# A change to a kernel

A Trainium2 kernel in raw Bass. Each change is traced through the code before it is run; then its result is given, and at the end why.

## The inputs

From the reference program:

~~~python
D_MODEL = 2048
BATCH = 1
SEQ = 256
DEPTH = 1
DEC_BATCH = 8
DEC_SEQ = 4
PAST_LEN = 1024
PAGE_SIZE = 128
ATTN_WIDTH = D_MODEL // 2
SSM_WIDTH = D_MODEL - ATTN_WIDTH
HEAD_DIM = 64
N_HEADS = ATTN_WIDTH // HEAD_DIM
N_KV_HEADS = 4
Q_PER_KV = N_HEADS // N_KV_HEADS
KV_WIDTH = N_KV_HEADS * HEAD_DIM
WINDOW = 128
BLOCK = 128
SSM_GROUP = 16
N_SSM_GROUPS = SSM_WIDTH // SSM_GROUP
STATE_DIM = 64
D_FF = 4 * D_MODEL
PROJ_WIDTH = ATTN_WIDTH + 2 * KV_WIDTH + SSM_WIDTH
EPS = 1e-6
NEG_INF = -1e30
DT_MIN = 1e-3
DT_MAX = 1e-1
kernel_name = 'hymba_swa_sink_s5_step'
_drawn_inputs = setup_inputs
def setup_inputs(seed: int = 0) -> dict:
    key = jax.random.key(seed)
    ks = jax.random.split(key, 32)
    f32 = jnp.float32
    nrm = lambda k, shape, s: jax.random.normal(k, shape, f32) * s
    gain = lambda k, shape: 1.0 + 0.05 * jax.random.normal(k, shape, f32)
    L = DEPTH
    G, P, H = N_SSM_GROUPS, STATE_DIM, SSM_GROUP
    a_im_base = math.pi * jnp.arange(P, dtype=f32)
    return {
        'x_prompt': nrm(ks[0], (BATCH, SEQ, D_MODEL), 1.0),
        'x_sample': nrm(ks[1], (DEC_BATCH, DEC_SEQ, D_MODEL), 1.0),
        'cache_k': nrm(ks[2], (L, DEC_BATCH, WINDOW, N_KV_HEADS, HEAD_DIM), 1.0),
        'cache_v': nrm(ks[3], (L, DEC_BATCH, WINDOW, N_KV_HEADS, HEAD_DIM), 1.0),
        'state_ssm_re': nrm(ks[4], (L, DEC_BATCH, G, P), 0.3),
        'state_ssm_im': nrm(ks[5], (L, DEC_BATCH, G, P), 0.3),
        'attn_norm_g': gain(ks[6], (L, D_MODEL)),
        'w_in': nrm(ks[7], (L, D_MODEL, PROJ_WIDTH), D_MODEL ** -0.5),
        'q_norm_g': gain(ks[8], (L, HEAD_DIM)),
        'k_norm_g': gain(ks[9], (L, HEAD_DIM)),
        'attn_sinks': nrm(ks[10], (L, N_HEADS), 1.0),
        'ssm_A_re': -0.5 + 0.01 * jax.random.normal(ks[11], (L, G, P), f32),
        'ssm_A_im': a_im_base + 0.01 * jax.random.normal(ks[12], (L, G, P), f32),
        'ssm_log_dt': jax.random.uniform(ks[13], (L, G), f32, math.log(DT_MIN), math.log(DT_MAX)),
        'ssm_B_re': nrm(ks[14], (L, G, P, H), (2 * H) ** -0.5),
        'ssm_B_im': nrm(ks[15], (L, G, P, H), (2 * H) ** -0.5),
        'ssm_C_re': nrm(ks[16], (L, G, H, P), (2 * P) ** -0.5),
        'ssm_C_im': nrm(ks[17], (L, G, H, P), (2 * P) ** -0.5),
        'ssm_D': nrm(ks[18], (L, SSM_WIDTH), 1.0),
        'w_glu': nrm(ks[19], (L, SSM_WIDTH, SSM_WIDTH), SSM_WIDTH ** -0.5),
        'b_glu': nrm(ks[20], (L, SSM_WIDTH), 0.01),
        'attn_out_g': gain(ks[21], (L, ATTN_WIDTH)),
        'ssm_out_g': gain(ks[22], (L, SSM_WIDTH)),
        'w_out': nrm(ks[23], (L, D_MODEL, D_MODEL), D_MODEL ** -0.5),
        'mlp_norm_g': gain(ks[24], (L, D_MODEL)),
        'w_mlp_up': nrm(ks[25], (L, D_MODEL, D_FF), D_MODEL ** -0.5),
        'w_mlp_down': nrm(ks[26], (L, D_FF, D_MODEL), D_FF ** -0.5),
    }
def setup_inputs(seed=0):
    import zlib
    import numpy as np
    out = dict(_drawn_inputs(seed))
    spreads = {}
    factors = {'q_norm_g': 2.949, 'ssm_A_re': 18.937, 'b_glu': 24.761}
    for name, (base, spread) in spreads.items():
        noise = np.random.default_rng([zlib.crc32(name.encode()), seed]).standard_normal(out[name].shape)
        drawn = base * np.exp(spread * noise) if base else spread * noise
        out[name] = __import__('jax').numpy.asarray(drawn.astype(out[name].dtype))
    for name, factor in factors.items():
        out[name] = (out[name] * factor).astype(out[name].dtype)
    return out
~~~

## The kernel

This version passes the check below. Parts that the changes do not touch are left out, as marked.

~~~python
from contextlib import ExitStack
import concourse.bass as bass
import numpy as np
from concourse import mybir
F32 = mybir.dt.float32
F32R = mybir.dt.float32r
ALU = mybir.AluOpType
ACT = mybir.ActivationFunctionType
AX = mybir.AxisListType
D_MODEL, SEQ, DEC_BATCH, DEC_SEQ = 2048, 256, 8, 4
ATTN_WIDTH = SSM_WIDTH = D_MODEL // 2
HEAD_DIM, N_KV_HEADS, Q_PER_KV, WINDOW = 64, 4, 4, 128
N_HEADS = N_KV_HEADS * Q_PER_KV
# ... lines 14 to 18 left out
P = 128
SAMPLE = DEC_BATCH * DEC_SEQ
TOK = SEQ + SAMPLE
KT = D_MODEL // P
# ... lines 23 to 25 left out
NCHUNK = SEQ // CHUNK
MASKED = -1e30
STEP_K, STEP_N = 2, 512
STEP_COLS = STEP_K * STEP_N
OUTS = STEP_N // P
SLOTS = 4
GROUP_STEPS = KT // STEP_K
HALF_STEPS = GROUP_STEPS // 2
S_U0, S_KV, S_U1, S_Q0, S_Q1 = 0, 8, 16, 24, 32
S_WA = 40
S_GLU = S_WA + 4 * HALF_STEPS
S_WS = S_GLU + 2 * HALF_STEPS
S_MLP = S_WS + 4 * HALF_STEPS
N_BLOCKS = 4
BLOCK_STEPS = 8 * GROUP_STEPS
# ... lines 41 to 53 stand in the diff
UNIT = {name: i for i, (name, _) in enumerate(UNITS)}
N_UNITS = len(UNITS)
STEPS_AT_END = {"g_u0": S_KV, "g_kv": S_U1, "g_u1": S_Q0, "g_q0": S_Q1, "g_q1": S_WA}
for _g in range(4):
    STEPS_AT_END[f"wa{_g}"] = S_WA + HALF_STEPS * (_g + 1)
    STEPS_AT_END[f"ws{_g}"] = S_WS + HALF_STEPS * (_g + 1)
    STEPS_AT_END[f"up{_g}"] = S_MLP + GROUP_STEPS * (_g + 1)
    if _g < 2:
        STEPS_AT_END[f"glu{_g}"] = S_GLU + HALF_STEPS * (_g + 1)
def steps_at_end(unit):
    if unit < N_UNITS:
        return STEPS_AT_END.get(UNITS[unit][0])
    return S_MLP + GROUP_STEPS * (4 + unit - N_UNITS + 1)
def small_units(unit):
    return sum(name not in STEPS_AT_END and name != "none" for name, _ in UNITS[:unit + 1])
def evacuations(unit):
    return sum(n for _, n in UNITS[unit % 2:unit + 1:2]) + len(
        range(N_UNITS + (unit - N_UNITS) % 2, unit + 1, 2))
SMALL = {}
def _small_columns():
    at = 0
    for name, width in (("g_in", KT), ("g_mlp", KT), ("g_attn", QT), ("g_ssm", QT), ("d_skip", QT),
                        ("b_glu", QT), ("g_q", 1), ("g_k", 1), ("sink_rows", 2),
                        ("sinks", N_HEADS), ("a_re", PAIRS), ("a_im", PAIRS), ("log_dt", PAIRS),
                        ("h0", 2 * PAIRS * DEC_BATCH), ("eps", 1)):
        SMALL[name] = slice(at, at + width)
        at += width
    return at
N_SMALL = _small_columns()
CONST = {"ident": slice(0, 128), "ones": slice(128, 256), "head_mean": slice(256, 384),
# ... lines 84 to 90 stand in the diff
    with ctx:
        place = [16512]
        def sb(name, cols, dt=F32, at=None):
            if at is None:
                at = place[0]
# ... lines 96 to 101 left out
        w_raw, _ = sb("w_raw", SLOTS * STEP_COLS)
        w_hi, _ = sb("w_hi", SLOTS * STEP_COLS, F32R)
        w_lo, _ = sb("w_lo", SLOTS * STEP_COLS, F32R)
        h_t, _ = sb("h_t", KT * TOK)
# ... lines 106 to 109 left out
        kv_t, _ = sb("kv_t", T4)
        v_tok, _ = sb("v_tok", 3 * KV_WIDTH)
        c_w, at_c = sb("c_w", 2 * PAIRS * 32)
        b_w, at_bw = sb("b_w", 2 * QT * P)
        powers, _ = sb("powers", 3 * PAIRS * CHUNK)
        t_1, at_t1 = sb("t_1", 2 * 16 * CHUNK)
        t_2, _ = sb("t_2", 2 * 16 * CHUNK)
        sq, at_sq = sb("sq", T4)
        au, _ = sb("au", T4)
        small, _ = sb("small", N_SMALL)
        const, _ = sb("const", N_CONST)
        r_b, _ = sb("r_b", TOK)
        ssq, _ = sb("ssq", TOK)
        stat, _ = sb("stat", 49)
        last_0, _ = sb("last_0", 2 * 16 * 9)
        x_g, _ = sb("x_g", KT * TOK, at=at_b)
        x_sq, _ = sb("x_sq", KT * TOK, at=at_b + 4 * KT * TOK)
        b_nat, _ = sb("b_nat", 2 * 1024, at=at_q)
        b_bar, _ = sb("b_bar", 2 * 1024, at=at_c)
        states, _ = sb("states", 2 * 16 * TOK, at=at_b)
        v_cache, _ = sb("v_cache", DEC_BATCH * KV_WIDTH, at=at_bw)
        a_hi_end = at_a + 4 * QT * 2 * TOK
        k_cache, _ = sb("k_cache", 2 * DEC_BATCH * WINDOW, at=at_a)
        s_samp, _ = sb("s_samp", 4 * 160, at=at_a + 8192)
        pt_samp, _ = sb("pt_samp", 512, at=at_a + 8192 + 2560)
        pt_new, _ = sb("pt_new", 512, at=at_a + 8192 + 2560 + 2048)
        at_bias = at_a + 8192 + 2560 + 2048 + 2048
        sample_bias, _ = sb("sample_bias", 4 * SAMPLE_KEYS, at=at_bias)
        samp_o, _ = sb("samp_o", 2 * P, at=at_bias + 2560)
        q_blk, _ = sb("q_blk", 2 * DEC_BATCH * 32, at=a_hi_end + 6144 + 6144)
        disc, _ = sb("disc", 14 * PAIRS, at=at_sq)
        ssq_part, _ = sb("ssq_part", TOK, at=at_t1)
        last_1, _ = sb("last_1", 2 * 16 * 9, at=at_bw)
        s_head, _ = sb("s_head", 4 * 384, at=a_hi_end)
        pt_head, _ = sb("pt_head", 2 * 4 * 384, at=a_hi_end + 6144)
        t_b, _ = sb("t_b", 2 * T4, at=at_q)
        s_relu, _ = sb("s_relu", 2 * T4, at=at_u)
        psum = ctx.enter_context(nc.psum_tensor("psum", [P, 8, 512], F32))
# ... lines 148 to 153 left out
        a4 = mov_a[:, :].rearrange("p (k h t) -> p k h t", h=2, t=TOK)
        b4 = mov_b[:, :].rearrange("p (k h t) -> p k h t", h=2, t=TOK)
# ... lines 156 to 168 left out
        sq3 = sq[:, :].rearrange("p (k t) -> p k t", t=TOK)
        au3 = au[:, :].rearrange("p (k t) -> p k t", t=TOK)
        st4 = states[:, :].rearrange("p (r j t) -> p r j t", r=2, t=TOK)
# ... lines 172 to 181 left out
        so3 = samp_o[:, :].rearrange("p (g c) -> p g c", g=2)
# ... lines 183 to 190 left out
        def gain(name, tiles, width=TOK):
            at = SMALL[name]
            return small[:, at.start + tiles.start:at.start + tiles.stop].unsqueeze(2) \
                .to_broadcast([P, tiles.stop - tiles.start, width])
        def over_tiles(ap, n):
            return ap.unsqueeze(1).to_broadcast([P, n, TOK])
        def banks(unit, n=OUTS, cols=TOK):
            b = 4 * (unit % 2)
            return psum[:, b:b + n, 0:cols]
# ... lines 200 to 212 left out
        psum_full = sem("psum_full")
        evacuated = [sem("evacuated_even"), sem("evacuated_odd")]
# ... lines 215 to 232 left out
        q_ready = sem("q_ready")
# ... lines 234 to 239 left out
        mix_raw = sem("mix_raw")
        mix_squared = sem("mix_squared")
        mix_gained = sem("mix_gained")
        mix_hi = sem("mix_hi")
        mix_lo = sem("mix_lo")
        mix_summed = sem("mix_summed")
# ... lines 246 to 258 left out
        last_copied = sem("last_copied")
        q_blk_zero = sem("q_blk_zero")
        block = ctx.enter_context(nc.Block())
        def unit_free(pe, unit, past=0):
            if unit >= 2:
                pe.wait_ge(evacuated[unit % 2], past * 4 + evacuations(unit - 2))
        def unit_full(eng, unit, past=0):
            steps = steps_at_end(unit)
            if steps is None:
                eng.wait_ge(psum_full, small_units(unit))
            else:
                eng.wait_ge(step_used, past * BLOCK_STEPS + steps)
        def unit_read(eng, unit, past=0):
            eng.wait_ge(evacuated[unit % 2], past * 4 + evacuations(unit))
        @block.sync
        def _(sp):
# ... lines 275 to 305 left out
            sp.dma_start(outs["vc"][:, :, :], ins["vc"][:, DEC_SEQ:WINDOW, :]).then_inc(stored, 16)
# ... lines 307 to 314 left out
            for half, kept in enumerate((last_0, last_1)):
                sp.wait_ge(last_copied, half + 1)
# ... lines 317 to 323 left out
        def _(act):
            def hi_part(n, past=0):
                act.wait_ge(raw_loaded[n % SLOTS], past * (16 * BLOCK_STEPS // SLOTS) + (n // SLOTS + 1) * 16)
                if n >= SLOTS:
                    act.wait_ge(step_used, past * BLOCK_STEPS + n - SLOTS + 1)
                nc.scalar.activation(hi3[:, n % SLOTS, :], raw3[:, n % SLOTS, :], ACT.Copy) \
                    .then_inc(hi_split, 1)
            def hi_parts(steps, past=0):
                for n in steps:
                    hi_part(n, past)
# ... lines 334 to 339 left out
            for k in range(4):
                act.wait_ge(x_gained, k + 1)
                nc.scalar.activation(a4[:, 4 * k:4 * k + 4, 0, :], xg3[:, 4 * k:4 * k + 4, :], ACT.Copy) \
                    .then_inc(x_hi, 1)
                hi_part(k)
            nc.scalar.activation(x_sq[:, :], h_t[:, :], ACT.Square).then_inc(x_squared, 1)
            def root(unit, mean):
                unit_full(act, unit)
                nc.scalar.activation(r_b[:, :], banks(unit, 1)[:, 0, :], ACT.Sqrt, bias=eps, scale=mean) \
                    .then_inc(evacuated[unit % 2], 1)
            hi_parts(range(4, 10))
            root(UNIT["rms_x"], 1.0 / D_MODEL)
            u = UNIT["b_turn"]
# ... lines 353 to 361 stand in the diff
                                         banks(u).rearrange("p (j r) t -> p j r t", r=2), ACT.Copy) \
# ... lines 363 to 372 stand in the diff
            act.wait_ge(c_loaded, 16)
            nc.scalar.mul(c4[:, 1, :, :], c4[:, 1, :, :], -1.0).then_inc(c_ready, 1)
            def head_scale(unit, dst, n):
                unit_full(act, unit)
                nc.scalar.activation(dst, banks(unit, n), ACT.Ln, bias=eps).then_inc(evacuated[unit % 2], 1)
            u = UNIT["kv_aux"]
            head_scale(u, sq3[:, 0:2, :], 2)
            b0 = 4 * (u % 2)
            nc.scalar.activation(v_tok[:, 0:512], psum[:, b0 + 2, 0:512], ACT.Copy).then_inc(evacuated[u % 2], 1)
            nc.scalar.activation(v_tok[0:SAMPLE, 512:768], psum[0:SAMPLE, b0 + 3, 0:256], ACT.Copy) \
                .then_inc(evacuated[u % 2], 1)
            unit_read(act, u)
            nc.scalar.activation(sq3[:, 0:2, :], sq3[:, 0:2, :], ACT.Exp, scale=-0.5).then_inc(rsqrt_ready, 1)
            hi_parts(range(28, 36))
            unit_read(act, UNIT["g_q0"])
            act.wait_ge(k_ready, 1)
            nc.scalar.activation(sq3, q3[:, 0:4, :], ACT.Square).then_inc(squared, 1)
            hi_parts(range(36, 40))
            head_scale(UNIT["qn0"], sq3, 4)
            unit_read(act, UNIT["qn0"])
            nc.scalar.activation(sq3, sq3, ACT.Exp, scale=-0.5).then_inc(rsqrt_ready, 1)
            hi_parts(range(40, 44))
            unit_read(act, UNIT["g_q1"])
            nc.scalar.activation(au3, q3[:, 4:8, :], ACT.Square).then_inc(squared, 1)
            head_scale(UNIT["qn1"], au3, 4)
            unit_read(act, UNIT["qn1"])
            nc.scalar.activation(au3, au3, ACT.Exp, scale=-0.5).then_inc(rsqrt_ready, 1)
            def exps(i):
# ... lines 401 to 407 left out
                for blk, cols in ((0, slice(0, 128)), (1, slice(128, 384))):
# ... lines 409 to 413 left out
            def soft_scale(n_softmax):
                act.wait_ge(sum_inverted, n_softmax + 1)
                if n_softmax == 1:
                    for b in range(4):
                        scaled = nc.scalar.activation(ss3[:, b, :], ss3[:, b, :], ACT.Copy,
                                                      scale=stat[:, 40 + b:41 + b])
                    scaled.then_inc(probs_ready, 1)
                    return
                for blk, cols in ((0, slice(0, 128)), (1, slice(128, 384))):
                    for b in range(4):
                        at = 16 + 4 * blk + b
                        scaled = nc.scalar.activation(sh3[:, b, cols], sh3[:, b, cols], ACT.Copy,
                                                      scale=stat[:, at:at + 1])
                scaled.then_inc(probs_ready, 1)
            def pt_out(i):
                u = UNIT[f"pt{i}"]
                unit_full(act, u)
                if i >= 2 and i % 2 == 0:
# ... lines 432 to 441 stand in the diff
                    act.wait_ge(last_copied, 2)
# ... lines 443 to 478 stand in the diff
            unit_read(act, UNIT["y0"])
            nc.scalar.activation(u3[:, 0:4, :], u3[:, 0:4, :], ACT.Gelu_apprx_tanh).then_inc(gelu_ready, 1)
            hi_parts(range(56, 60))
            unit_read(act, UNIT["y1"])
            nc.scalar.activation(u3[:, 4:8, :], u3[:, 4:8, :], ACT.Gelu_apprx_tanh).then_inc(gelu_ready, 1)
            for m in range(2):
                act.wait_ge(gelu_ready, m + 1)
                nc.scalar.activation(a4[:, 8 + 4 * m:12 + 4 * m, 0, :], u3[:, 4 * m:4 * m + 4, :], ACT.Copy) \
                    .then_inc(g_hi, 1)
            for m in range(2):
                hi_parts(range(60 + 4 * m, 64 + 4 * m))
                u = UNIT[f"glu{m}"]
                unit_full(act, u)
                if m == 0:
                    act.wait_ge(added, 4)
                for o in range(4):
                    at = SMALL["b_glu"].start + 4 * m + o
# ... lines 496 to 502 stand in the diff
                act.wait_ge(added, 4 + g + 1)
                act.wait_ge(h_summed, g) if g else act.wait_ge(mix_summed, 4)
                nc.scalar.activation(sq3, h3[:, 4 * g:4 * g + 4, :], ACT.Square).then_inc(h_squared, 1)
                act.wait_ge(h_gained, g + 1)
                nc.scalar.activation(a4[:, 4 * g:4 * g + 4, 0, :], au3, ACT.Copy).then_inc(h_hi, 1)
            for g in range(4):
                if g:
                    hi_parts(range(68 + 4 * g, 72 + 4 * g))
                h_parts(g)
            def mlp_hi(group, past=0, last=False):
                n = S_MLP + GROUP_STEPS * group + SLOTS
                hi_parts(range(n, n + GROUP_STEPS - (SLOTS if last else 0)), past)
            def relu_part(g, past=0, before=0):
                act.wait_ge(hid_ready, past * 4 + (before + g + 1))
                nc.scalar.activation(b4[:, 4 * g:4 * g + 4, 0, :], sr4[:, g % 2, :, :], ACT.Copy) \
# ... lines 518 to 532 left out
        def _(dve):
# ... lines 534 to 549 left out
            def tt(out, x, y, op):
                return nc.vector.tensor_tensor(out, x, y, op)
# ... lines 552 to 596 left out
            tt(ci, ci, inv, ALU.mult).then_inc(disc_ready, 1)
            def gain_x(k):
                dve.wait_ge(x_loaded[k], 16)
                tt(xg3[:, 4 * k:4 * k + 4, :], h3[:, 4 * k:4 * k + 4, :], gain("g_in", slice(4 * k, 4 * k + 4)),
                   ALU.mult).then_inc(x_gained, 1)
            def lo_x(k):
                dve.wait_ge(x_hi, k + 1)
                tt(a4[:, 4 * k:4 * k + 4, 1, :], xg3[:, 4 * k:4 * k + 4, :],
                   a4[:, 4 * k:4 * k + 4, 0, :].bitcast(F32), ALU.subtract).then_inc(x_lo, 1)
# ... lines 606 to 620 left out
            def project_out(name, dst):
                u = UNIT[name]
                unit_full(dve, u)
                tt(dst, banks(u), over_tiles(r_b[:, :], OUTS), ALU.mult).then_inc(evacuated[u % 2], 1)
            one_over_root(UNIT["rms_x"])
            project_out("g_u0", u3[:, 0:4, :])
            def multiply_add(dst, re, im, src, t1, t2, final=False):
                link(tt(t1, re, src, ALU.mult))
                link(tt(t2, im, src, ALU.mult))
                dve.wait_ge(dve_done, own[0] - 1)
                link(tt(dst, dst, t1, ALU.add))
                linked()
                if final:
                    tt(dst, dst, t2[:, ::-1, :, :], ALU.add).then_inc(scanned, 1)
                    return
                link(tt(dst, dst, t2[:, ::-1, :, :], ALU.add))
                linked()
            a3 = pw4[:, :, :, 0]
            def by_pair(j0, n):
                re = a3[:, 0, j0:j0 + 16].unsqueeze(1).unsqueeze(3).to_broadcast([P, 2, 16, n])
                im = a3[:, 1:3, j0:j0 + 16].unsqueeze(3).to_broadcast([P, 2, 16, n])
                return re, im
            prompt = st4[:, :, :, 0:SEQ].rearrange("p r j (c s) -> p r j c s", s=CHUNK)
            sample = st4[:, :, :, SEQ:TOK].rearrange("p r j (n i) -> p r j n i", i=DEC_SEQ)
            def scan_sample(half):
                re, im = by_pair(16 * half, DEC_BATCH)
                for i in range(DEC_SEQ):
                    src = h0v[:, :, 16 * half:16 * half + 16, :] if i == 0 else sample[:, :, :, :, i - 1]
                    multiply_add(sample[:, :, :, :, i], re, im, src, t1v[:, :, :, 0:DEC_BATCH],
                                 t2v[:, :, :, 0:DEC_BATCH])
            def scan_inside(half, steps):
                re, im = by_pair(16 * half, NCHUNK)
                for s in steps:
                    multiply_add(prompt[:, :, :, :, s], re, im, prompt[:, :, :, :, s - 1], t1v, t2v)
            def scan_across(half, chunks):
                js = slice(16 * half, 16 * half + 16)
                re = pw4[:, 0, js, :].unsqueeze(1).to_broadcast([P, 2, 16, CHUNK])
                im = pw4[:, 1:3, js, :]
# ... lines 659 to 681 stand in the diff
                dve.wait_ge(rsqrt_ready, 2 + m)
                nc.vector.scalar_tensor_tensor(q3[:, 4 * m:4 * m + 4, :], q3[:, 4 * m:4 * m + 4, :],
                                               stat[:, 48:49], buf, ALU.mult, ALU.mult).then_inc(q_ready, 1)
            dve.wait_ge(q_blk_zero, 1)
            dve.wait_ge(q_ready, 2)
            for half in range(2):
                rows = slice(64 * half, 64 * half + 64)
                for g in range(2):
                    src = q3[rows, 4 * g:4 * g + 4, SEQ:TOK].rearrange("p r (n i) -> p n r i", i=DEC_SEQ)
                    dst = qb4[rows, g, :, 16 * half:16 * half + 16].rearrange("p n (r i) -> p n r i", i=DEC_SEQ)
                    copied = nc.vector.tensor_copy(dst, src)
            copied.then_inc(qblk_ready, 1)
            def y_out(half):
                u = UNIT[f"y{half}"]
                unit_full(dve, u)
                for o in range(4):
                    q = 4 * half + o
                    at = SMALL["d_skip"].start + q
                    done = nc.vector.scalar_tensor_tensor(u3[:, q, :], u3[:, q, :], small[:, at:at + 1],
                                                          banks(u)[:, o, :], ALU.mult, ALU.add)
                done.then_inc(evacuated[u % 2], 1)
            delta = const[:, CONST["delta"]]
            def soft_max(i):
                u = UNIT[f"sc{i}"]
                unit_full(dve, u)
                for b in range(4):
                    t, half = 2 * i + b // 2, b % 2
                    head = (2 * (t // 4) + half) * Q_PER_KV + t % 4
                    biased = nc.vector.scalar_tensor_tensor(sh3[:, b, :], delta, SLOPES[head],
                                                            banks(u, 4, 384)[:, b, :], ALU.mult, ALU.add)
                biased.then_inc(evacuated[u % 2], 1)
                unit_read(dve, u)
                link(nc.vector.tensor_reduce(stat[:, 0:4], sh3[:, :, 0:128], AX.X, ALU.max))
                link(nc.vector.tensor_reduce(stat[:, 4:8], sh3[:, :, 128:384], AX.X, ALU.max))
                linked()
                m = stat[:, 0:8].rearrange("p (k b) -> p k b", k=2)
                at = SMALL["sinks"].start + 4 * i
                sink = small[:, at:at + 4].unsqueeze(1).to_broadcast([P, 2, 4])
                link(tt(m, m, sink, ALU.max))
                linked()
                link(nc.vector.tensor_scalar(stat[:, 8:16], stat[:, 0:8], -1.0, None, ALU.mult))
                linked()
                tt(stat[:, 24:32].rearrange("p (k b) -> p k b", k=2), sink,
                   stat[:, 8:16].rearrange("p (k b) -> p k b", k=2), ALU.add).then_inc(max_ready, 1)
            def invert_sum(n_softmax):
                dve.wait_ge(exp_ready, n_softmax)
                link(tt(stat[:, 16:24], stat[:, 16:24], stat[:, 24:32], ALU.add))
                linked()
                nc.vector.reciprocal(stat[:, 16:24], stat[:, 16:24]).then_inc(sum_inverted, 1)
            def sample_max():
                u = UNIT["ssc"]
                unit_full(dve, u)
                dve.wait_ge(bias_loaded, 16)
                bias = sample_bias[:, :].rearrange("p (b s) -> p b s", b=4)
                tt(ss3, banks(u, 4, SAMPLE_KEYS), bias, ALU.add).then_inc(evacuated[u % 2], 1)
                unit_read(dve, u)
                link(nc.vector.tensor_reduce(stat[:, 32:36], ss3, AX.X, ALU.max))
                linked()
                sink = small[:, SMALL["sink_rows"]].unsqueeze(2).to_broadcast([P, 2, 2])
# ... lines 741 to 743 left out
                link(nc.vector.tensor_scalar(stat[:, 36:40], stat[:, 32:36], -1.0, None, ALU.mult))
                linked()
                tt(stat[:, 44:48].rearrange("p (g b) -> p g b", g=2), sink,
                   stat[:, 36:40].rearrange("p (g b) -> p g b", g=2), ALU.add).then_inc(max_ready, 1)
            def invert_sample_sum():
                dve.wait_ge(exp_ready, 2)
# ... lines 750 to 758 stand in the diff
                else:
                    link(nc.vector.tensor_reduce(ssq_part[:, :], sq3.rearrange("p k t -> p t k"), AX.X, ALU.add))
                    linked()
                    tt(ssq[:, :], ssq[:, :], ssq_part[:, :], ALU.add).then_inc(mix_summed, 1)
                    dve.wait_ge(mix_summed, m + 1)
            def mix_lo_part(m, dst, hi):
                dve.wait_ge(mix_hi, m + 1)
                dve.wait_ge(mix_gained, m + 1)
                tt(dst, au3, hi.bitcast(F32), ALU.subtract).then_inc(mix_lo, 1)
            def attention_out(g):
# ... lines 769 to 781 stand in the diff
                for k in range(done[0], min(done[0] + n, 2 * (CHUNK - 1))):
                    if k < CHUNK - 1:
                        scan_inside(1, [k + 1])
                    else:
                        scan_across(1, [k - CHUNK + 2])
                done[0] += n
            soft_max(0)
            sample_max()
# ... lines 790 to 805 stand in the diff
            scan_more(2)
            def scale_out(name, m):
                u = UNIT[name]
                unit_full(dve, u)
                if m >= 2:
                    dve.wait_ge(added, m - 1)
                tt(tb4[:, m % 2, :, :], banks(u), over_tiles(r_b[:, :], OUTS), ALU.mult) \
                    .then_inc(evacuated[u % 2], 1)
            one_over_root(UNIT["rms_a"])
            scale_out("wa0", 0)
            scan_more(4)
            scale_out("wa1", 1)
            scan_more(4)
            scale_out("wa2", 2)
            scan_more(4)
            scale_out("wa3", 3)
            scan_more(30)
            lo_parts(range(56, 60))
            y_out(1)
            for m in range(2):
                dve.wait_ge(g_hi, m + 1)
                tt(a4[:, 8 + 4 * m:12 + 4 * m, 1, :], u3[:, 4 * m:4 * m + 4, :],
                   a4[:, 8 + 4 * m:12 + 4 * m, 0, :].bitcast(F32), ALU.subtract).then_inc(g_lo, 1)
            for m in range(2):
                lo_parts(range(60 + 4 * m, 64 + 4 * m))
# ... lines 831 to 837 stand in the diff
            def residual_out(g):
                scale_out(f"ws{g}", 4 + g)
                dve.wait_ge(added, 4 + g + 1)
                if g == 0:
# ... lines 842 to 844 left out
                tt(au3, h3[:, 4 * g:4 * g + 4, :], gain("g_mlp", slice(4 * g, 4 * g + 4)), ALU.mult) \
                    .then_inc(h_gained, 1)
                dve.wait_ge(h_squared, g + 1)
                if g == 0:
                    unit_full(dve, UNIT["rms_s"])
                    nc.vector.tensor_reduce(ssq[:, :], sq3.rearrange("p k t -> p t k"), AX.X, ALU.add) \
                        .then_inc(h_summed, 1)
                else:
                    link(nc.vector.tensor_reduce(ssq_part[:, :], sq3.rearrange("p k t -> p t k"), AX.X, ALU.add))
# ... lines 854 to 856 left out
                tt(a4[:, 4 * g:4 * g + 4, 1, :], au3, a4[:, 4 * g:4 * g + 4, 0, :].bitcast(F32), ALU.subtract) \
# ... lines 858 to 862 left out
            def mlp_lo(group, past=0, last=False):
                n = S_MLP + GROUP_STEPS * group + SLOTS
                lo_parts(range(n, n + GROUP_STEPS - (SLOTS if last else 0)), past)
            def up_out(unit, g, past=0, split_before=0):
                unit_full(dve, unit, past)
                if g >= 2:
                    dve.wait_ge(hid_lo, past * 4 + (split_before + g - 1))
                nc.vector.tensor_scalar(sr4[:, g % 2, :, :], banks(unit), 0.0, None, ALU.max) \
                    .then_inc(evacuated[unit % 2], 1)
# ... lines 872 to 874 left out
            def down_out(g, past=0):
# ... lines 876 to 878 left out
                tt(tb4[:, g % 2, :, :], banks(unit), over_tiles(r_b[:, :], OUTS), ALU.mult) \
                    .then_inc(evacuated[unit % 2], 1)
# ... lines 881 to 898 left out
        def _(pool):
# ... lines 900 to 905 left out
            def tt(out, x, y, op):
                return nc.gpsimd.tensor_tensor(out, x, y, op)
# ... lines 908 to 948 left out
            def copy_last(half):
# ... lines 950 to 954 left out
                copied.then_inc(last_copied, 1)
# ... lines 956 to 986 left out
        def _(pe):
            def mm(out, lhs_t, rhs, start=True, stop=True):
                return nc.tensor.matmul(out, lhs_t, rhs, start=start, stop=stop)
            def gemm(unit, first_step, n_steps, mov, tile0, past=0, past_units=0, ready=None, part=None):
                part = part or range(n_steps)
                if part.start == 0:
                    unit_free(pe, unit, past_units)
                for i in part:
                    n = first_step + i
                    pe.wait_ge(lo_split[n % SLOTS], past * (BLOCK_STEPS // SLOTS) + (n // SLOTS + 1))
                    for kk in range(STEP_K):
                        k = STEP_K * i + kk
                        if ready:
                            ready(k)
                        for o in range(OUTS):
                            out = banks(unit)[:, o, :]
                            w_h = hi4[:, n % SLOTS, kk, o * P:(o + 1) * P]
                            w_l = lo4[:, n % SLOTS, kk, o * P:(o + 1) * P]
                            x_h, x_l = mov[:, tile0 + k, 0, :], mov[:, tile0 + k, 1, :]
                            mm(out, w_h, x_h, start=k == 0, stop=False)
                            mm(out, w_h, x_l, start=False, stop=False)
                            last_mm = mm(out, w_l, x_h, start=False, stop=k == n_steps * STEP_K - 1)
                    last_mm.then_inc(step_used, 1)
            def parts_ready(signal, before=0):
                def ready(k):
                    if k % 4 == 0:
                        pe.wait_ge(signal, before + k // 4 + 1)
                return ready
            def sum_over_features(unit, signal, count):
# ... lines 1016 to 1025 stand in the diff
                        j = 16 * half + 2 * k + jj
                        rows = slice(32 * (j % 4), 32 * (j % 4) + 32)
                        for r in range(2):
                            done = mm(banks(u)[:, 2 * jj + r, :], bw4[rows, r, j // 4, :], u3[rows, j // 4, :])
                    done.then_inc(psum_full, 1)
            def project_states(half):
# ... lines 1032 to 1035 left out
                for o in range(4):
                    for jj in range(4):
                        j = 16 * half + 4 * o + jj
                        out = psum[32 * jj:32 * jj + 32, 4 * (u % 2) + o, 0:TOK]
                        for r in range(2):
                            done = mm(out, c4[:, r, j, :], st4[:, r, j % 16, :], start=r == 0, stop=r == 1)
                done.then_inc(psum_full, 1)
            def head_means(name, squares, n):
                u = UNIT[name]
                unit_free(pe, u)
                for k in range(n):
                    done = mm(banks(u)[:, k, :], head_mean, squares[:, k, :])
                return done
            def scores(i):
                u = UNIT[f"sc{i}"]
                unit_free(pe, u)
                for b in range(4):
                    t, rows = 2 * i + b // 2, slice(64 * (b % 2), 64 * (b % 2) + 64)
                    out = banks(u, 4, 384)[:, b, :]
# ... lines 1055 to 1057 left out
            def turn_probs(i, n_softmax):
# ... lines 1059 to 1061 left out
                for b in range(4):
                    for k in range(3):
                        cols = slice(128 * k, 128 * k + 128)
                        done = nc.tensor.transpose(banks(u, 4, 384)[:, b, cols], sh3[:, b, cols], ident)
                done.then_inc(psum_full, 1)
            def attend(g):
                u = UNIT[f"pv{g}"]
                unit_free(pe, u)
                unit_read(pe, UNIT[f"pt{2 * g}"])
                unit_read(pe, UNIT[f"pt{2 * g + 1}"])
                for r in range(4):
                    for half in range(2):
                        rows = slice(64 * half, 64 * half + 64)
                        cols = slice(64 * (2 * g + half), 64 * (2 * g + half) + 64)
                        probs = pt4[:, r // 2, 2 * (r % 2) + half, :]
                        out = psum[rows, 4 * (u % 2) + r, 0:SEQ]
# ... lines 1078 to 1081 left out
            gemm(UNIT["g_u0"], S_U0, GROUP_STEPS, a4, 0, ready=parts_ready(x_lo), part=range(6))
            pe.wait_ge(const_loaded, 16)
            sum_over_features(UNIT["rms_x"], x_summed, 1)
            u = UNIT["b_turn"]
            unit_free(pe, u)
            pe.wait_ge(bbar_ready, 1)
            for r in range(2):
                for q in range(QT):
                    turned = nc.tensor.transpose(
                        banks(u, 4, 512)[:, 2 * r + q // 4, (q % 4) * P:(q % 4 + 1) * P],
# ... lines 1092 to 1102 stand in the diff
            b0 = 4 * (UNIT["kv_aux"] % 2)
            for g in range(2):
                for t in range(2):
                    nc.tensor.transpose(psum[:, b0 + 2, t * KV_WIDTH + g * P:t * KV_WIDTH + (g + 1) * P],
                                        kv3[:, 2 + g, t * P:(t + 1) * P], ident)
                turned = nc.tensor.transpose(psum[0:SAMPLE, b0 + 3, g * P:(g + 1) * P],
                                             kv3[:, 2 + g, SEQ:TOK], ident)
            turned.then_inc(psum_full, 1)
            gemm(UNIT["g_q0"], S_Q0, GROUP_STEPS, a4, 0)
            gemm(UNIT["g_q1"], S_Q1, GROUP_STEPS, a4, 0, part=range(4))
            pe.wait_ge(squared, 2)
            head_means("qn0", sq3, 4).then_inc(psum_full, 1)
            gemm(UNIT["g_q1"], S_Q1, GROUP_STEPS, a4, 0, part=range(4, GROUP_STEPS))
            pe.wait_ge(squared, 3)
            head_means("qn1", au3, 4).then_inc(psum_full, 1)
            pe.wait_ge(k_ready, 1)
            pe.wait_ge(q_ready, 1)
            scores(0)
            u = UNIT["ssc"]
            unit_free(pe, u)
            pe.wait_ge(qblk_ready, 1)
            pe.wait_ge(kc_loaded, 16)
            for g in range(2):
                for n in range(DEC_BATCH):
                    out = psum[32 * (n % 4):32 * (n % 4) + 32, 4 * (u % 2) + 2 * g + n // 4, :]
                    mm(out[:, 0:WINDOW], qb4[:, g, n, :], kc4[:, g, n, :])
# ... lines 1129 to 1138 stand in the diff
            for b in range(4):
                nc.tensor.transpose(psum[:, 4 * (u % 2), b * P:(b + 1) * P], ss3[:, b, 0:WINDOW], ident)
                turned = nc.tensor.transpose(psum[0:SAMPLE, 4 * (u % 2) + 1, b * P:(b + 1) * P],
# ... lines 1142 to 1151 stand in the diff
            unit_read(pe, UNIT["spt"])
            pe.wait_ge(vc_loaded, 16)
            for g in range(2):
                for half in range(2):
                    cols = slice(64 * (2 * g + half), 64 * (2 * g + half) + 64)
                    out = psum[64 * half:64 * half + 64, 4 * (u % 2) + g, 0:P]
                    mm(out, v3[0:SAMPLE, 2, cols], ptn[0:SAMPLE, g, :, half, :], stop=False)
                    for n in range(DEC_BATCH):
                        done = mm(out[:, 16 * n:16 * n + 16], vc3[:, n, cols], pts[:, g, n, half, :],
                                  start=False, stop=n == DEC_BATCH - 1)
# ... lines 1162 to 1166 left out
            gemm(UNIT["wa0"], S_WA, HALF_STEPS, a4, 0, ready=parts_ready(mix_lo))
            sum_over_features(UNIT["rms_a"], mix_summed, 2)
            for g in range(1, 4):
                gemm(UNIT[f"wa{g}"], S_WA + HALF_STEPS * g, HALF_STEPS, a4, 0)
            project_states(1)
            gemm(UNIT["glu0"], S_GLU, HALF_STEPS, a4, QT, ready=parts_ready(g_lo))
            gemm(UNIT["glu1"], S_GLU + HALF_STEPS, HALF_STEPS, a4, QT)
            gemm(UNIT["ws0"], S_WS, HALF_STEPS, b4, 0, ready=parts_ready(mix_lo, 2))
            sum_over_features(UNIT["rms_s"], mix_summed, 4)
            for g in range(1, 4):
                gemm(UNIT[f"ws{g}"], S_WS + HALF_STEPS * g, HALF_STEPS, b4, 0)
            for g in range(2):
                gemm(UNIT[f"up{g}"], S_MLP + GROUP_STEPS * g, GROUP_STEPS, a4, 0,
# ... lines 1180 to 1238 left out
    put("g_attn", _tiles(x["attn_out_g"][0][head_order], QT))
    put("g_ssm", _tiles(x["ssm_out_g"][0], QT))
# ... lines 1241 to 1276 left out
    before = np.where(j >= i, -(i + P - j), MASKED)
# ... lines 1278 to 1281 left out
    for n4, half, r, i, g, nb in np.ndindex(4, 2, Q_PER_KV, DEC_SEQ, 2, 2):
# ... lines 1283 to 1312 left out
~~~

## The check

Each version is built for the chip and then run in the instruction-level simulator with its race detector on. The run must end, and the outputs must be finite and agree with the reference within bounds. A version can fail by a data race, a semaphore race, a deadlock, NaN or inf, wrong values, a read of memory that it has not written, or a refusal by the build. The simulator fills memory that was never written with NaN and refuses most reads of bytes that still belong to an earlier tile.

## Change 1, to the kernel above

~~~diff
--- before.py
+++ after.py
@@ -41,13 +41,13 @@
 N_STEPS = S_MLP + N_BLOCKS * BLOCK_STEPS
 POOL_SPLITS = range(12, S_WA + 16)
 UNITS = (
-    [("g_u0", 1), ("rms_x", 1), ("none", 0), ("b_turn", 1), ("g_kv", 1), ("bu0_0", 1)]
-    + [x for k in range(1, 8) for x in (("none", 0), (f"bu0_{k}", 1))]
-    + [("g_u1", 1), ("kv_aux", 3), ("g_q0", 1), ("g_q1", 1), ("qn0", 1), ("qn1", 1),
-       ("sc0", 1), ("ssc", 1), ("y0", 1), ("bu1_0", 1), ("bu1_1", 1), ("pt0", 1), ("sc1", 1),
-       ("bu1_2", 1), ("bu1_3", 1), ("spt", 2), ("pt1", 1), ("bu1_4", 1), ("bu1_5", 1),
-       ("sc2", 1), ("bu1_6", 1), ("bu1_7", 1), ("pv0", 1), ("spv", 1), ("pt2", 1), ("sc3", 1), ("pt3", 1),
-       ("pv1", 1), ("wa0", 1), ("rms_a", 1), ("wa1", 1), ("wa2", 1), ("wa3", 1), ("y1", 1),
+    [("g_u0", 1), ("rms_x", 1), ("none", 0), ("b_turn", 1)]
+    + [(f"bu0_{k}", 1) for k in range(8)]
+    + [("g_kv", 1), ("g_u1", 1), ("kv_aux", 3), ("g_q0", 1), ("none", 0), ("g_q1", 1), ("qn0", 1),
+       ("qn1", 1), ("sc0", 1), ("ssc", 1), ("y0", 1)]
+    + [(f"bu1_{k}", 1) for k in range(8)]
+    + [("pt0", 1), ("sc1", 1), ("spt", 2), ("pt1", 1), ("sc2", 1), ("pv0", 2), ("spv", 1), ("pt2", 1),
+       ("sc3", 1), ("pt3", 1), ("none", 0), ("pv1", 2), ("wa0", 1), ("rms_a", 1), ("wa1", 1), ("wa2", 1), ("wa3", 1), ("y1", 1),
        ("glu0", 1), ("glu1", 1), ("ws0", 1), ("rms_s", 1), ("ws1", 1), ("ws2", 1), ("ws3", 1),
        ("up0", 1), ("up1", 1), ("rms_h", 1), ("up2", 1), ("up3", 1)]
 )
@@ -84,7 +84,7 @@
          "delta": slice(384, 768)}
 N_CONST = 768
 SAMPLE_KEYS = WINDOW + SAMPLE
-ACROSS_BEFORE_Q1 = 11
+ACROSS_BEFORE_Q1 = 16
 SLOPES = [2.0 ** (-8.0 * (h + 1) / N_HEADS) for h in range(N_HEADS)]
 def build_program(nc, ins, outs):
     ctx = ExitStack()
@@ -353,9 +353,9 @@
             unit_full(act, u)
             nc.scalar.activation(b_w[:, :].rearrange("p (b n) -> p b n", b=4), banks(u, 4, 512), ACT.Copy) \
                 .then_inc(evacuated[u % 2], 1)
-            hi_parts(range(10, 14))
-            def bu_out(half, ks):
-                for k in ks:
+            hi_parts(range(10, 12))
+            def bu_out(half):
+                for k in range(0, 8, 2):
                     u = UNIT[f"bu{half}_{k}"]
                     unit_full(act, u)
                     nc.scalar.activation(st4[:, :, 2 * k:2 * k + 2, :].rearrange("p r j t -> p j r t"),
@@ -363,10 +363,8 @@
                         .then_inc(evacuated[u % 2], 1)
             act.wait_ge(powers_ready, 1)
             act.wait_ge(x_summed, 1)
-            for k in range(6):
-                bu_out(0, [k])
-                hi_part(14 + k)
-            bu_out(0, [6, 7])
+            bu_out(0)
+            hi_parts(range(12, 20))
             unit_read(act, UNIT["g_kv"])
             nc.scalar.activation(sq3[:, 0:2, :], kv3[:, 0:2, :], ACT.Square).then_inc(squared, 1)
             hi_parts(range(20, 28))
@@ -432,10 +430,21 @@
                     unit_full(act, UNIT["pv0"])
                 nc.scalar.activation(pt4[:, i % 2, :, :], banks(u, 4, 384), ACT.Copy) \
                     .then_inc(evacuated[u % 2], 1)
-            def mix_parts(m, dst):
-                act.wait_ge(mix_raw, m + 1)
-                if m:
-                    act.wait_ge(mix_summed, m)
+            def attention_squares(g):
+                u = UNIT[f"pv{g}"]
+                unit_full(act, u)
+                act.wait_ge(mix_summed, g) if g else act.wait_ge(q_ready, 1)
+                nc.scalar.activation(sq3[:, :, 0:SEQ], banks(u, 4, SEQ), ACT.Square).then_inc(evacuated[u % 2], 1)
+                unit_read(act, UNIT["spv"])
+                nc.scalar.activation(sq3[:, :, SEQ:TOK].rearrange("p r (n i) -> p r n i", i=DEC_SEQ),
+                                     so3[:, g, :].rearrange("p (n r i) -> p r n i", r=Q_PER_KV, i=DEC_SEQ),
+                                     ACT.Square).then_inc(mix_squared, 1)
+            def attention_hi(g):
+                act.wait_ge(mix_gained, g + 1)
+                nc.scalar.activation(a4[:, 4 * g:4 * g + 4, 0, :], au3, ACT.Copy).then_inc(mix_hi, 1)
+            def ssm_parts(m, dst):
+                act.wait_ge(mix_raw, m - 1)
+                act.wait_ge(mix_summed, m)
                 nc.scalar.activation(sq3, au3, ACT.Square).then_inc(mix_squared, 1)
                 act.wait_ge(mix_gained, m + 1)
                 if m == 2:
@@ -443,36 +452,35 @@
                 nc.scalar.activation(dst, au3, ACT.Copy).then_inc(mix_hi, 1)
             exps(0)
             exps(1)
+            unit_full(act, UNIT["y0"])
+            act.wait_ge(last_copied, 1)
+            bu_out(1)
             soft_scale(0)
             soft_scale(1)
-            unit_full(act, UNIT["y0"])
-            act.wait_ge(last_copied, 1)
-            bu_out(1, range(0, 2))
             pt_out(0)
             exps(2)
-            bu_out(1, range(2, 4))
-            soft_scale(2)
             u = UNIT["spt"]
             unit_full(act, u)
             b0 = 4 * (u % 2)
             nc.scalar.activation(pt_samp[:, :], psum[:, b0, 0:512], ACT.Copy).then_inc(evacuated[u % 2], 1)
             nc.scalar.activation(pt_new[0:SAMPLE, :], psum[0:SAMPLE, b0 + 1, 0:512], ACT.Copy) \
                 .then_inc(evacuated[u % 2], 1)
+            soft_scale(2)
             pt_out(1)
-            bu_out(1, range(4, 6))
             exps(3)
-            bu_out(1, range(6, 8))
-            soft_scale(3)
             u = UNIT["spv"]
             unit_full(act, u)
             nc.scalar.activation(so3, psum[:, 4 * (u % 2):4 * (u % 2) + 2, 0:P], ACT.Copy) \
                 .then_inc(evacuated[u % 2], 1)
-            mix_parts(0, a4[:, 0:4, 0, :])
+            attention_squares(0)
+            soft_scale(3)
+            attention_hi(0)
             pt_out(2)
             exps(4)
             soft_scale(4)
             pt_out(3)
-            mix_parts(1, a4[:, 4:8, 0, :])
+            attention_squares(1)
+            attention_hi(1)
             hi_parts(range(44, 48))
             root(UNIT["rms_a"], 1.0 / ATTN_WIDTH)
             hi_parts(range(48, 56))
@@ -496,7 +504,7 @@
                     gate = nc.scalar.activation(tb4[:, m, o, :], banks(u)[:, o, :], ACT.Sigmoid,
                                                 bias=small[:, at:at + 1])
                 gate.then_inc(evacuated[u % 2], 1)
-                mix_parts(2 + m, b4[:, 4 * m:4 * m + 4, 0, :])
+                ssm_parts(2 + m, b4[:, 4 * m:4 * m + 4, 0, :])
             hi_parts(range(68, 72))
             root(UNIT["rms_s"], 1.0 / SSM_WIDTH)
             def h_parts(g):
@@ -659,23 +667,32 @@
                 for c in chunks:
                     carry = prompt[:, :, :, c - 1, CHUNK - 1].unsqueeze(3).to_broadcast([P, 2, 16, CHUNK])
                     multiply_add(prompt[:, :, :, c, :], re, im, carry, t1v, t2v, final=c == NCHUNK - 1)
+            def bu_out(half):
+                for k in range(1, 8, 2):
+                    u = UNIT[f"bu{half}_{k}"]
+                    unit_full(dve, u)
+                    nc.vector.tensor_copy(st4[:, :, 2 * k:2 * k + 2, :].rearrange("p r j t -> p j r t"),
+                                          banks(u).rearrange("p (j r) t -> p j r t", r=2)) \
+                        .then_inc(evacuated[u % 2], 1)
             def states_there(half):
                 unit_read(dve, UNIT[f"bu{half}_6"])
                 unit_read(dve, UNIT[f"bu{half}_7"])
             dve.wait_ge(powers_ready, 1)
+            bu_out(0)
             states_there(0)
+            scan_sample(0)
+            scan_inside(0, range(1, 6))
             project_out("g_kv", kv3)
-            scan_sample(0)
-            scan_inside(0, range(1, 10))
+            scan_inside(0, range(6, 14))
             project_out("g_u1", u3[:, 4:8, :])
             dve.wait_ge(rsqrt_ready, 1)
             nc.vector.scalar_tensor_tensor(kv3[:, 0:2, :], kv3[:, 0:2, :], small[:, SMALL["g_k"]],
                                            sq3[:, 0:2, :], ALU.mult, ALU.mult).then_inc(k_ready, 1)
             link(nc.vector.tensor_scalar(stat[:, 48:49], small[:, SMALL["g_q"]], HEAD_DIM ** -0.5, None, ALU.mult))
-            scan_inside(0, range(10, 16))
-            scan_across(0, range(1, 4))
+            scan_inside(0, range(14, 16))
+            scan_across(0, range(1, 8))
             project_out("g_q0", q3[:, 0:4, :])
-            scan_across(0, range(4, ACROSS_BEFORE_Q1))
+            scan_across(0, range(8, ACROSS_BEFORE_Q1))
             project_out("g_q1", q3[:, 4:8, :])
             scan_across(0, range(ACROSS_BEFORE_Q1, CHUNK))
             for m, buf in ((0, sq3), (1, au3)):
@@ -750,9 +767,8 @@
                 link(tt(stat[:, 40:44], stat[:, 40:44], stat[:, 44:48], ALU.add))
                 linked()
                 nc.vector.reciprocal(stat[:, 40:44], stat[:, 40:44]).then_inc(sum_inverted, 1)
-            def mix_gain(m, name):
+            def mix_sum(m):
                 dve.wait_ge(mix_squared, m + 1)
-                tt(au3, au3, gain(name, slice(4 * (m % 2), 4 * (m % 2) + 4)), ALU.mult).then_inc(mix_gained, 1)
                 if m % 2 == 0:
                     nc.vector.tensor_reduce(ssq[:, :], sq3.rearrange("p k t -> p t k"), AX.X, ALU.add) \
                         .then_inc(mix_summed, 1)
@@ -769,13 +785,15 @@
                 u = UNIT[f"pv{g}"]
                 if g:
                     dve.wait_ge(mix_lo, g)
-                unit_full(dve, u)
-                nc.vector.tensor_copy(au3[:, :, 0:SEQ], banks(u, 4, SEQ)).then_inc(evacuated[u % 2], 1)
+                dve.wait_ge(evacuated[u % 2], evacuations(u) - 1)
+                tt(au3[:, :, 0:SEQ], banks(u, 4, SEQ), gain("g_attn", slice(4 * g, 4 * g + 4), SEQ), ALU.mult) \
+                    .then_inc(evacuated[u % 2], 1)
                 unit_read(dve, UNIT["spv"])
-                nc.vector.tensor_copy(au3[:, :, SEQ:TOK].rearrange("p r (n i) -> p r n i", i=DEC_SEQ),
-                                      so3[:, g, :].rearrange("p (n r i) -> p r n i", r=Q_PER_KV, i=DEC_SEQ)) \
-                    .then_inc(mix_raw, 1)
-                mix_gain(g, "g_attn")
+                tt(au3[:, :, SEQ:TOK].rearrange("p r (n i) -> p r n i", i=DEC_SEQ),
+                   so3[:, g, :].rearrange("p (n r i) -> p r n i", r=Q_PER_KV, i=DEC_SEQ),
+                   gain("g_attn", slice(4 * g, 4 * g + 4), DEC_BATCH).unsqueeze(3)
+                   .to_broadcast([P, Q_PER_KV, DEC_BATCH, DEC_SEQ]), ALU.mult).then_inc(mix_gained, 1)
+                mix_sum(g)
                 mix_lo_part(g, a4[:, 4 * g:4 * g + 4, 1, :], a4[:, 4 * g:4 * g + 4, 0, :])
             done = [0]
             def scan_more(n):
@@ -790,16 +808,22 @@
             y_out(0)
             invert_sum(1)
             invert_sample_sum()
-            soft_max(1)
-            invert_sum(3)
-            soft_max(2)
-            invert_sum(4)
+            dve.wait_ge(last_copied, 1)
+            bu_out(1)
             states_there(1)
             scan_sample(1)
+            soft_max(1)
+            scan_more(1)
+            invert_sum(3)
+            scan_more(4)
+            soft_max(2)
+            scan_more(1)
+            invert_sum(4)
+            scan_more(1)
             attention_out(0)
+            scan_more(2)
+            soft_max(3)
             scan_more(1)
-            soft_max(3)
-            scan_more(2)
             invert_sum(5)
             scan_more(4)
             attention_out(1)
@@ -831,7 +855,9 @@
                 unit_read(dve, UNIT[f"glu{m}"])
                 dve.wait_ge(mix_lo, 2 + m)
                 tt(au3, u3[:, 4 * m:4 * m + 4, :], tb4[:, m, :, :], ALU.mult).then_inc(mix_raw, 1)
-                mix_gain(2 + m, "g_ssm")
+                dve.wait_ge(mix_squared, 2 + m + 1)
+                tt(au3, au3, gain("g_ssm", slice(4 * m, 4 * m + 4)), ALU.mult).then_inc(mix_gained, 1)
+                mix_sum(2 + m)
                 mix_lo_part(2 + m, b4[:, 4 * m:4 * m + 4, 1, :], b4[:, 4 * m:4 * m + 4, 0, :])
             lo_parts(range(68, 72))
             one_over_root(UNIT["rms_s"])
@@ -1016,10 +1042,10 @@
                 unit_free(pe, unit)
                 pe.wait_ge(signal, count)
                 mm(banks(unit, 1)[:, 0, :], ones, ssq[:, :]).then_inc(psum_full, 1)
-            def project_pairs(half, ks):
+            def project_pairs(half):
                 unit_read(pe, UNIT["b_turn"])
                 unit_read(pe, UNIT[f"g_u{half}"])
-                for k in ks:
+                for k in range(8):
                     u = UNIT[f"bu{half}_{k}"]
                     unit_free(pe, u)
                     for jj in range(2):
@@ -1092,11 +1118,8 @@
                         bbar4[:, r, 4 * q:4 * q + 4, :].rearrange("p j c -> p (j c)"), ident)
             turned.then_inc(psum_full, 1)
             gemm(UNIT["g_u0"], S_U0, GROUP_STEPS, a4, 0, part=range(6, GROUP_STEPS))
-            gemm(UNIT["g_kv"], S_KV, GROUP_STEPS, a4, 0, part=range(2))
-            for k in range(6):
-                project_pairs(0, [k])
-                gemm(UNIT["g_kv"], S_KV, GROUP_STEPS, a4, 0, part=range(k + 2, k + 3))
-            project_pairs(0, [6, 7])
+            project_pairs(0)
+            gemm(UNIT["g_kv"], S_KV, GROUP_STEPS, a4, 0)
             gemm(UNIT["g_u1"], S_U1, GROUP_STEPS, a4, 0)
             pe.wait_ge(squared, 1)
             head_means("kv_aux", sq3, 2)
@@ -1129,10 +1152,9 @@
                     done = mm(out[:, WINDOW:WINDOW + SAMPLE], qb4[:, g, n, :], kv3[:, g, SEQ:TOK])
             done.then_inc(psum_full, 1)
             project_states(0)
-            project_pairs(1, range(0, 2))
+            project_pairs(1)
             turn_probs(0, 1)
             scores(1)
-            project_pairs(1, range(2, 4))
             u = UNIT["spt"]
             unit_free(pe, u)
             pe.wait_ge(probs_ready, 2)
@@ -1142,10 +1164,8 @@
                                              ss3[:, b, WINDOW:WINDOW + SAMPLE], ident)
             turned.then_inc(psum_full, 1)
             turn_probs(1, 3)
-            project_pairs(1, range(4, 6))
             pe.wait_ge(q_ready, 2)
             scores(2)
-            project_pairs(1, range(6, 8))
             attend(0)
             u = UNIT["spv"]
             unit_free(pe, u)
~~~

### Trace

1. The hunks in order.
- `UNITS`: `bu0_k` goes in one run before `g_kv`, `bu1_k` in one run after `y0`; `pv0` and `pv1` count 2; `none` stands before `g_q1` and `pv1`.
- `ACROSS_BEFORE_Q1` 11 to 16.
- ACT: `hi_parts` reordered, `bu_out` takes even k only; `mix_parts` splits into `attention_squares`, `attention_hi`, `ssm_parts`; the attention sequence is reordered.
- DVE: new `bu_out` for odd k; `mix_gain` becomes `mix_sum`; `attention_out` multiplies straight from PSUM; scans are redistributed.
- PE: `project_pairs` runs all 8 at once; `g_kv` runs whole.

2. Numbering: g_u0 0, rms_x 1, b_turn 3, bu0 4..11, g_kv 12, g_u1 13, kv_aux 14, g_q0 15, g_q1 17, qn0 18, qn1 19, sc0 20, ssc 21, y0 22, bu1 23..30, pt0 31, sc1 32, spt 33, pt1 34, sc2 35, pv0 36, spv 37, pt2 38, sc3 39, pt3 40, pv1 42, wa0 43, rms_a 44, y1 48. Printed PE order gives `psum_full` b_turn 2, bu0 3..10, kv_aux 11, qn0 12, qn1 13, sc0 14, ssc 15, y0 16, bu1 17..24, pt0 25, sc1 26, spt 27, pt1 28, sc2 29, pv0 30, spv 31, which equals `small_units`. The calls for pt2, sc3, pt3 and pv1 are left out; both UNITS lists keep them in the same order.

3. Can two engines' increments meet one wait on `evacuated`? bu0 even k are units 4, 6, 8, 10 (even semaphore, ACT); odd k are 5, 7, 9, 11 (odd, DVE). For bu1, k=0 is unit 23 (odd, ACT), k=1 is 24 (even, DVE), and k=7 is 30 (even, DVE). PE writes unit 6 only after `evacuations(4)`, so increments of one parity stay in sequence. b_turn (ACT, odd) and g_u0 (DVE, even) are awaited by `unit_read` before unit 4. ACT and DVE drain opposite bank halves, so the two never touch one bank together here.

4. Does DVE overwrite `x_g` or `x_sq` too early? `states` is 36864 bytes, exactly both. ACT waits `x_summed`; DVE's `bu_out(0)` does not. But PE's `rms_x` waits x_summed 1, and psum_full 4, which DVE needs for bu0_1, follows it. ACT's reads of x_g were awaited through `x_hi`. Closed. For half 1, DVE has passed `unit_full` of y0 in `y_out(0)` and waits `last_copied` 1, so PE and Pool have both finished with half 0.

5. Early split order. ACT issues hi 10 and 11; `hi_part(11)` waits step_used 8, all of g_u0. PE then runs bu0, needing b_turn and g_u0 evacuated and, from bu0_2 on, the unit two before. After bu_out(0), hi 12 waits step_used 9, which g_kv step 8 supplies from its existing split; hi 19 waits 16, the end of g_kv; hi 20..27 wait 17..24, inside g_u1. Does Pool split step 12 before it computes the powers? That would now be a cycle with `powers_ready`, but the Pool order is left out; nothing printed shows it.

6. Middle units. g_kv needs bu0_6 (ACT), g_u1 needs bu0_7 (DVE), kv_aux needs g_kv. DVE drains g_kv after five inside steps, with no dependence on PE beyond g_kv itself. Inside ranges 1..5, 6..13, 14..15 cover 1..15. Across ranges 1..7 and 8..15 include the final chunk, if CHUNK is 16 as `range(10, 16)` in the old code implies; the last range is then empty. qn0 takes the even banks while g_q1 is open in the odd ones, so its starts cannot disturb that accumulation.

7. Half 1. PE: y0, bu1, pt0, sc1, spt, pt1, sc2, pv0, spv. ACT: exps 0 and 1, bu_out, scales 0 and 1, pt_out(0), exps(2), spt, scale 2, pt_out(1), exps(3), spv. DVE's `invert_sum(1)` and the sample sum precede its bu_out and depend only on exps. pt0 waits bu1_6; sc1 waits bu1_7; spt waits pt0 evacuated; pt1 waits sc1; sc2 waits both spt copies; pv0 waits pt1. exps(2) waits soft_max(1), fed by sc1, which PE issues before spt. No cycle here.

8. pv0 has two readers. ACT squares it, increment one. DVE waits `evacuations(u) - 1`; every earlier even increment (pt1 by ACT, sc1 by DVE) precedes pv0, so that value requires ACT's square. DVE then reads the banks alone. The Trainium skill's PSUM page says that two engines on one bank and quadrant collide even when both read; this wait closes that. pt2 needs both increments. The same holds for pv1 after pt3 (even, ACT).

9. Remaining loop: soft_scale(3) waits sum_inverted 4, from invert_sum(4), which DVE issues before attention_out(0). DVE then waits mix_hi 1, which follows soft_scale(3). soft_max(3) needs sc3 after pt2, and pv0 is drained by then. ACT reaches attention_squares(1) after pt_out(3), and DVE reaches attention_out(1) after invert_sum(5). It progresses.

10. Buffers. attention_squares(0) overwrites sq3 after q_ready 1, the end of DVE's read; round 1 waits mix_summed 1. au3 for g=1 waits mix_lo 1, which follows mix_hi 1, so ACT has finished reading. samp_o lies at at_a+17408..18432; a4[:,7,0] is 16128..17280, just short, and a4[:,7,1] is 17280..18432. DVE writes the latter only after mix_squared 2 and its own so3 read. attention_hi(0) stays below 8064 and PE has finished with k_cache there.

11. Do partial increments expose half-written au3 or sq3? The second operation of each pair carries mix_gained or mix_squared. The skill's PSUM page states that ScalarE and VectorE queues are strict FIFO, and the first operation of each pair also has an `evacuated` increment; DVE waits for ACT's directly. ACT's au3 read relies on the DVE queue, the shape of the old mix_raw pair.

12. Operands: the gain for the prompt is [P,4,256]; for the sample [P,4,8] unsqueezed to [P,4,8,4], matching au3 and so3 as p r n i. The tile slice 4g..4g+4 equals the old one. The copies in DVE's bu_out are fp32 PSUM to SBUF, three free dims. One PSUM input per instruction.

13. Counts for SSM: mix_raw now has only two increments, and `m - 1` gives 1 and 2. mix_squared and mix_gained reach 3 and 4, mix_summed waits are 2 and 3. The ssq addition in round 1 follows mix_squared 2, which follows mix_summed 1. N_UNITS becomes 61; `evacuations` starts its second range by the parity of `unit - N_UNITS`, which agrees with `unit % 2` only for even N_UNITS? For unit 61, it is range(61, 62, 2), one entry, and unit 62 begins at 62, so counts stay right. up3 is 60 and the first down unit is 61, so banks still alternate.

14. Forecast: every changed access traced has an ordering line. The riskiest is the double read of pv0 and pv1, closed by `dve.wait_ge(evacuated[u % 2], evacuations(u) - 1)`. Residual doubt lies in the left-out Pool and SP order. A pass is expected.

Verdict before the run: it passes the check (chance of passing: 85 in 100).

### Result

The version passed the check.

## Why change 1 passed

A near version failed with a data race:

~~~text
PsumBankConflict: PSUM bank conflict (core 0): DVE READ(psum) and the earlier Activation READ(psum) both use PSUM bank 0, partitions 0-31, and nothing orders them: the earlier instruction is Activation instruction #132 and engine DVE is only synchronized with Activation instructions through #130.
Prior Instruction I-586 : ACT Activation wait:S[q_ready]>=1 out=[dt.float32@sq_64_set:[[1152, 128], [288, 4], [1, 256]]] in=[dt.float32@psum_set:[[4096, 128], [512, 4], [1, 256]], 0, 1, 0] func=ActivationFunctionType.Square  update:S[evacuated_even]++1
[cut]
~~~

From that version to this one:

~~~diff
--- before.py
+++ after.py
@@ -786,5 +786,5 @@
                 if g:
                     dve.wait_ge(mix_lo, g)
-                unit_full(dve, u)
+                dve.wait_ge(evacuated[u % 2], evacuations(u) - 1)
                 tt(au3[:, :, 0:SEQ], banks(u, 4, SEQ), gain("g_attn", slice(4 * g, 4 * g + 4), SEQ), ALU.mult) \
                     .then_inc(evacuated[u % 2], 1)
~~~

The riskiest new access is the double read of attention output in PSUM. `attention_squares` makes ACT read the `pv` banks, and `attention_out` makes DVE read the same ones. In the old kernel only DVE read them; ACT worked from `au3` after `mix_raw`.

`pv0` is unit 36, so it uses banks 0 to 3, and its UNITS count is now 2. `evacuations(36)` is 20. All earlier even units give 18, and ACT's square makes 19. `dve.wait_ge(evacuated[u % 2], evacuations(u) - 1)` therefore cannot pass before that square completes. DVE's own multiply gives 20, the value that PE needs before it writes `pt2` there.

The near version had `unit_full(dve, u)`, which only proves that PE has finished. Its message names the Square I-586, which waits on `q_ready` and reads bank 0, against a DVE read, with DVE synchronized only through Activation instruction #130 while the square is #132. That is ACT's read in `attention_squares(0)` against DVE's first multiply.

The deciding rule comes from the message, and the Trainium skill's PSUM page agrees: two engines on one bank and quadrant collide, reads against reads included. The near version's hazard is thus real on trn2 by that page; no chip run of either version is shown.

The trace in hindsight. The forecast was right. Step 8 decided it: it found both readers of `pv0`, took DVE's wait as needing ACT's square, and cited the rule that two reads collide. The near version's message confirms that this wait is what prevents the conflict. Recounted, the wait value is 19 and the full count 20. The unit numbers of step 2, the addresses of step 10 and the counts of step 13 also hold. 

Step 5 left the Pool order open, whether step 12 is split before the powers, and step 14 left Pool and SP order open; the pass shows no deadlock or race there in the simulator. Step 6 inferred CHUNK as 16 from the old range.

To carry over. When a change gives a PSUM bank a second reader on another engine, check that one reader waits for the other's completion and not merely for the matmul, and that the count freeing the bank includes both reads.
